# A change to a kernel

A Trainium2 kernel in raw Bass. Each change is traced through the code before it is run; then its result is given, and at the end why.

## The inputs

From the reference program:

~~~python
D_MODEL = 1024
BATCH = 1
SEQ = 1024
DEPTH = 1
DEC_BATCH = 8
DEC_SEQ = 1
PAST_LEN = 8192
PAGE_SIZE = 128
MIX_WIDTH = D_MODEL
SB_WIDTH = MIX_WIDTH // 2
SSM_WIDTH = MIX_WIDTH - SB_WIDTH
SB_HEAD_DIM = 64
SB_HEADS = SB_WIDTH // SB_HEAD_DIM
SB_BIAS_INIT = -8.0
SSM_GROUP = 16
SSM_GROUPS = SSM_WIDTH // SSM_GROUP
SSM_STATE = 64
D_FF = 2816
N_MEM = 256
X_HEADS = 4
X_HEAD_DIM = D_MODEL // X_HEADS
Q_BLOCK = 128
EPS = 1e-6
DT_MIN = 0.001
DT_MAX = 0.1
A_RE_CLIP = -1e-4
kernel_name = 'hymba_stickbreak_s5_macaron_step'
F32 = jnp.float32
~~~

The reference program's inputs, by name, type and shape:

~~~text
x_prompt: float32 [1, 1024, 1024]
x_sample: float32 [8, 1, 1024]
cache_k: float32 [1, 640, 128, 8, 64]
cache_v: float32 [1, 640, 128, 8, 64]
state_ssm_re: float32 [1, 8, 32, 64]
state_ssm_im: float32 [1, 8, 32, 64]
cache_mem_k: float32 [1, 8, 256, 4, 256]
cache_mem_v: float32 [1, 8, 256, 4, 256]
page_table: int32 [8, 64]
mem_prompt: float32 [1, 256, 1024]
g_ffn1: float32 [1, 1024]
w_ffn1_gate: float32 [1, 1024, 2816]
w_ffn1_up: float32 [1, 1024, 2816]
w_ffn1_down: float32 [1, 2816, 1024]
g_mix: float32 [1, 1024]
w_in: float32 [1, 1024, 2048]
sb_bias: float32 [1, 8]
ssm_a_re: float32 [1, 32, 64]
ssm_a_im: float32 [1, 32, 64]
ssm_log_dt: float32 [1, 32]
ssm_b_re: float32 [1, 32, 64, 16]
ssm_b_im: float32 [1, 32, 64, 16]
ssm_c_re: float32 [1, 32, 16, 64]
ssm_c_im: float32 [1, 32, 16, 64]
ssm_d: float32 [1, 512]
w_glu: float32 [1, 512, 512]
b_glu: float32 [1, 512]
g_sb_out: float32 [1, 512]
g_ssm_out: float32 [1, 512]
w_out: float32 [1, 1024, 1024]
g_xattn: float32 [1, 1024]
g_mem: float32 [1, 1024]
w_xq: float32 [1, 1024, 1024]
w_xk: float32 [1, 1024, 1024]
w_xv: float32 [1, 1024, 1024]
w_xo: float32 [1, 1024, 1024]
g_ffn2: float32 [1, 1024]
w_ffn2_gate: float32 [1, 1024, 2816]
w_ffn2_up: float32 [1, 1024, 2816]
w_ffn2_down: float32 [1, 2816, 1024]
g_final: float32 [1024]
~~~

## The kernel

This version passes the check below. Parts that the changes do not touch are left out, as marked.

~~~python
import math
from contextlib import ExitStack
import concourse.bass as bass
from concourse import mybir
from concourse.alu_op_type import AluOpType as ALU
F32 = mybir.dt.float32
F32R = mybir.dt.float32r
I32 = mybir.dt.int32
ACT = mybir.ActivationFunctionType
AX = mybir.AxisListType
ds = bass.ds
P = 128
# ... lines 13 to 15 left out
NS = 8
NT = NP + NS
D = 1024
# ... lines 19 to 26 left out
class Stream:
    def __init__(self, k, name, width=D):
        self.k, self.width = k, width
        self.landed = [k.sem(f"{name}_landed{r}") for r in range(RAW_RING)]
        self.hi_done = k.sem(f"{name}_hi_done")
        self.lo_done = k.sem(f"{name}_lo_done")
    def credits_dve(self, dve):
        dve.sem_inc(self.lo_done, RAW_RING)
    def load(self, eng, n, c, src, shape=None):
        eng.wait_ge(self.lo_done, n + 1)
        dst = self.k.raw[:, c % RAW_RING, 0:self.width]
        if shape:
            dst = dst.rearrange("p (k m) -> p k m", k=shape)
        eng.dma_start(dst, src).then_inc(self.landed[c % RAW_RING], 16)
# ... lines 41 to 66 left out
class Norm:
    def __init__(self, k, name, tiles, src, blocks, gain, hi, lo, square, tmp, root, aux, banks, first=None):
        self.first = first or (lambda t: 0)
        self.k, self.tiles, self.src, self.blocks, self.gain = k, tiles, src, blocks, gain
        self.hi, self.lo, self.square, self.tmp, self.root, self.aux, self.banks = hi, lo, square, tmp, root, aux, banks
        self.squared, self.summed, self.rooted, self.inverse, self.scaled, self.hi_done, self.lo_done = (
            k.sem(f"{name}_{s}") for s in ("squared", "summed", "rooted", "inverse", "scaled", "hi_done", "lo_done"))
# ... lines 74 to 143 left out
class Late:
    def __init__(self, k, name, tiles, src, gain, hi, lo, square, acc, root, mean, banks):
        self.k, self.tiles, self.src, self.gain = k, tiles, src, gain
        self.hi_, self.lo_, self.square_, self.acc, self.root, self.mean_, self.banks = hi, lo, square, acc, root, mean, banks
        self.hi_done, self.lo_done, self.squared, self.added, self.summed, self.averaged, self.rooted, self.inverse = (
            k.sem(f"{name}_{s}") for s in ("hi_done", "lo_done", "squared", "added", "summed", "averaged", "rooted", "inverse"))
# ... lines 150 to 152 left out
    def count(self):
# ... lines 154 to 207 left out
class Project:
    def __init__(self, k, name, count, src, hi, lo, tiles, banks, blocks=KD, late=None):
        self.k, self.count, self.src, self.hi_, self.lo_, self.late = k, count, src, hi, lo, late
        self.tiles, self.banks, self.blocks = tiles, banks, blocks
        self.w = Stream(k, name, blocks * P)
        self.summed = k.sem(f"{name}_summed")
        self.drained = k.sem(f"{name}_drained")
        assert 6 * len(tiles) % len(banks) == 0 and (count < 12 or count % 6 >= 3)
# ... lines 216 to 227 left out
    def credits_drain(self, eng):
        eng.sem_inc(self.drained, len(self.banks))
    def act(self, act, drain=None, ahead=True):
        T = len(self.tiles)
# ... lines 232 to 271 left out
        T = len(self.tiles)
# ... lines 273 to 285 left out
        T = len(self.tiles)
# ... lines 287 to 301 left out
        self.units(pe, step)
# ... lines 303 to 312 stand in the diff
    def chunks(self, t):
        span = NS * self.PERIOD
        return range(min(t, span) * NS * self.CHUNKS // span, min(t + 1, span) * NS * self.CHUNKS // span)
    def sample(self, t, after):
        b, rest = divmod(t - after + 1, self.PERIOD)
# ... lines 318 to 334 stand in the diff
        self.values = a["cache_v"].rearrange("g p n -> p g n")
        self.kt = k.at(f"{name}_kt", [P, self.KR, self.KC * 512])
        self.vt = k.at(f"{name}_vt", [P, self.VR, 512])
        self.q = k.at(f"{name}_q", [P, 512])
        self.z = k.at(f"{name}_z", [P, 512])
        self.zb = k.at(f"{name}_zb", [P, 512])
        self.e = k.at(f"{name}_e", [P, 512])
        self.w = k.at(f"{name}_w", [P, 512])
        self.mask = k.at(f"{name}_mask", [P, 512])
        self.own = k.at(f"{name}_own", [P, 512])
        self.later_sb = self.own
        self.tri = k.at(f"{name}_tri", [P, P])
        self.bias = k.at(f"{name}_bias", [P, NS])
        self.pages = k.at(f"{name}_pages", [1, NS * self.PAGES], I32)
        self.tables_in = k.sem(f"{name}_tables_in")
        self.consts = k.sem(f"{name}_consts")
        self.q_in = k.sem(f"{name}_q_in")
        self.k_in = [k.sem(f"{name}_k_in{r}") for r in range(self.KR)]
# ... lines 353 to 358 stand in the diff
        self.sums = k.sem(f"{name}_sums")
        self.later = k.sem(f"{name}_later")
        self.within = k.sem(f"{name}_within")
        self.logw = k.sem(f"{name}_logw")
        self.weighted = k.sem(f"{name}_w_done")
        self.v_used = k.sem(f"{name}_v_used")
        self.own_done = k.sem(f"{name}_own_done")
        self.columns_done = k.sem(f"{name}_columns")
        self.stored = k.sem(f"{name}_stored")
    def load_tables(self, sp):
        sp.dma_start(self.pages[:, :], self.k.a["page_table"].rearrange("b g -> (b g)").rearrange("(a n) -> a n", a=1)).then_inc(self.tables_in, 16)
        sp.dma_start(self.bias[:, :], self.k.a["sb_bias"].rearrange("(a n) -> a n", a=1).to_broadcast([P, NS])).then_inc(self.tables_in, 16)
        sp.wait_ge(self.tables_in, 32)
# ... lines 372 to 378 stand in the diff
            sp.dma_start(self.q[:, :], self.k.qs_dram[b:b + 1, :].to_broadcast([P, 512])).then_inc(self.q_in, 16)
        for j in range(self.KC):
            at = b * self.PAGES + c * self.KC + j
            page = sp.value_load(self.pages[0:1, at:at + 1], min_val=0, max_val=639)
            sp.dma_start(self.kt[:, n % self.KR, j * 512:(j + 1) * 512], self.keys[:, ds(page, 1), :]).then_inc(self.k_in[n % self.KR], 16)
    def prepare(self, pool):
        pool.memset(self.tri[:, :], 1.0).then_inc(self.consts, 1)
        pool.memset(self.mask[:, :], 1.0).then_inc(self.consts, 1)
        pool.wait_ge(self.consts, 2)
        pool.affine_select(out=self.tri[:, :], in_=self.tri[:, :], compare_op=ALU.is_ge, fill=0.0, base=0,
                           pattern=[[-1, P]], channel_multiplier=1).then_inc(self.consts, 1)
        for c in range(4):
            rows = self.mask[32 * c:32 * c + 32, :]
            pool.wait_ge(self.consts, 3 + 2 * c)
            pool.affine_select(out=rows, in_=rows, compare_op=ALU.is_ge, fill=0.0, base=512 * c,
                               pattern=[[1, 512]], channel_multiplier=-64).then_inc(self.consts, 1)
            pool.wait_ge(self.consts, 4 + 2 * c)
            pool.affine_select(out=rows, in_=rows, compare_op=ALU.is_ge, fill=0.0, base=63 - 512 * c,
                               pattern=[[-1, 512]], channel_multiplier=64).then_inc(self.consts, 1)
        pool.wait_ge(self.consts, 11)
        pool.wait_ge(self.tables_in, 32)
    def load_v(self, pool, n):
        if n >= self.VR:
            pool.wait_ge(self.v_used, n // 4 - self.VR // 4 + 1)
        page = pool.value_load(self.pages[0:1, n:n + 1], min_val=0, max_val=639)
        pool.dma_start(self.vt[:, n % self.VR], self.values[:, ds(page, 1), :]).then_inc(self.v_in[n % self.VR], 16)
    def score(self, v, n):
# ... lines 406 to 413 left out
        v.wait_ge(self.k_in[r], (n // self.KR + 1) * 32)
        v.tensor_tensor(keys, keys, q, ALU.mult).then_inc(self.k_times_q, 1)
    def score_heads(self, v, n):
        c, r = n % 32, n % self.KR
# ... lines 418 to 425 stand in the diff
        v.scalar_tensor_tensor(out=view(self.zb), in0=view(self.z), scalar=0.125,
                               in1=self.bias[:, :].rearrange("p (a h) -> p a h", a=1).to_broadcast([P, self.PAGES, NS]),
                               op0=ALU.mult, op1=ALU.add).then_inc(self.biased, 1)
    def softplus(self, v, b):
        v.wait_ge(self.kept, b * 3 + 3)
        v.scalar_tensor_tensor(out=self.e[:, :], in0=self.zb[:, :], scalar=0.0, in1=self.e[:, :], op0=ALU.max,
                               op1=ALU.add).then_inc(self.softplus_done, 1)
# ... lines 433 to 439 stand in the diff
            v.tensor_tensor_scan(self.later_sb[:, last - 8 + h::-8], self.k.ones[:, 0:self.PAGES - 1],
                                 self.k.ps[7][:, last + h:8 + h - 1:-8] if h else self.k.ps[7][:, last:7:-8],
# ... lines 442 to 448 left out
    def own_heads(self, v, b):
        v.wait_ge(self.v_used, (b + 1) * 16)
        v.wait_ge(self.logw, 2 * min(b + 2, NS))
        if b == 0:
            v.wait_ge(self.consts, 11)
        v.tensor_tensor(self.own[:, :], self.k.ps[6][:, :], self.mask[:, :], ALU.mult).then_inc(self.own_done, 1)
    def log_keep(self, act, b):
# ... lines 456 to 459 left out
        act.activation(self.e[:, :], self.zb[:, :], ACT.Abs).then_inc(self.kept, 1)
        act.wait_ge(self.kept, b * 3 + 1)
        act.activation(self.e[:, :], self.e[:, :], ACT.Exp, scale=-1.0).then_inc(self.kept, 1)
        act.wait_ge(self.kept, b * 3 + 2)
# ... lines 464 to 472 stand in the diff
                       ACT.Copy).then_inc(self.stored, 1)
    def page_sums(self, pe, b):
# ... lines 475 to 477 left out
        pe.matmul(self.k.ps[7][:, :], self.k.ones[:, :], self.e[:, :], start=True, stop=True).then_inc(self.sums, 1)
    def within_page(self, pe, b):
        if b == 0:
            pe.wait_ge(self.consts, 11)
        pe.wait_ge(self.later, b * 9 + 9)
        pe.matmul(self.k.ps[7][:, :], self.tri[:, :], self.e[:, :], start=True, stop=True).then_inc(self.within, 1)
    def weigh(self, pe, n):
        b, quad = divmod(n, 16)
        if quad == 0:
            pe.wait_ge(self.weighted, b + 1)
            if b:
                pe.wait_ge(self.stored, b)
        for c in range(4):
            p = n * 4 + c
            pe.wait_ge(self.v_in[p % self.VR], (p // self.VR + 1) * 16)
            i = pe.matmul(self.k.ps[6][32 * c:32 * c + 32, :], self.w[:, quad * 32:(quad + 1) * 32], self.vt[:, p % self.VR],
                          start=quad == 0, stop=quad == 15)
        i.then_inc(self.v_used, 1)
    def columns(self, pe, b):
        pe.wait_ge(self.own_done, b + 1)
        for j in range(4):
# ... lines 499 to 504 stand in the diff
        self.ctx = ExitStack()
        self.cursor = (nc.sbuf_base + 31) // 32 * 32
        self.persistent()
    def sem(self, name):
        return self.nc.alloc_semaphore(name=name)
    def at(self, name, shape, dt=F32):
# ... lines 511 to 516 left out
    def persistent(self):
# ... lines 518 to 525 left out
        self.ones = self.at("ones", [P, P])
        self.gains = self.at("gains", [P, 7, KD])
        self.b_glu = self.at("b_glu", [P, 4])
        self.osT = self.at("osT", [P, 4, NS])
        self.psum = self.ctx.enter_context(nc.psum_tensor("banks", [P, 8 * 512], F32))
        self.ps = [self.psum[:, b * 512:(b + 1) * 512] for b in range(8)]
        self.arena = self.cursor
        self.ssm_angle, self.ssm_ck, self.ssm_gt, self.ssm_rot, self.ssm_states = 13, 60, 66, 210, 28
        scratch = lambda name, shape: nc.dram_tensor(name, shape, F32).ap()
        self.ck_dram = [scratch(f"ck{i}_scratch", [P, 16 * 9 * 16]) for i in range(2)]
        self.gm_dram = [scratch(f"gm{i}_scratch", [P, 2048]) for i in range(2)]
        self.rot_dram = [scratch(f"rot{i}_scratch", [P, 2048]) for i in range(2)]
        self.kg_dram = scratch("kg_scratch", [16, 32 * P])
        self.smalls_dram = scratch("smalls_scratch", [P, 560])
# ... lines 540 to 545 stand in the diff
        T, L, C, G = 16, 8, 16, 32
        SAMPLES = KD * NS
# ... lines 548 to 575 left out
        rows = place("a_rows", [P, 4, P], 62)
# ... lines 577 to 607 left out
        at = {item: n for n, item in enumerate(order)}
# ... lines 609 to 621 left out
        with nc.Block() as block:
            @block.sync
            def _(sp):
                sp.dma_start(xs[:, :], a["x_sample"]).then_inc(q["x_in"], 16)
                for n in range(len(units)):
                    if n >= RING:
                        sp.wait_ge(q["used"], n - RING + 1)
# ... lines 629 to 640 left out
            def _(pool):
                pool.memset(self.ones[:, :], 1.0).then_inc(q["consts"], 1)
                pool.memset(self.ident[:, :], 0.0).then_inc(q["consts"], 1)
                pool.wait_ge(q["consts"], 2)
                pool.affine_select(out=self.ident[:, :], in_=self.ident[:, :], compare_op=ALU.not_equal,
                                   fill=1.0, base=0, pattern=[[-1, P]], channel_multiplier=1).then_inc(q["consts"], 1)
# ... lines 647 to 677 left out
            def _(act):
# ... lines 679 to 703 left out
                def squares(tb):
                    act.wait_ge(xp_in[tb % 4], 16 * (tb // 4 + 1))
                    for h in range(2):
# ... lines 707 to 709 left out
                        act.activation(unused[:, :], xp[:, tb % 4, h * 512:(h + 1) * 512], ACT.Square,
                                       accum_out=ss[:, tb, h:h + 1]).then_inc(q["p_squared"], 1)
# ... lines 712 to 774 left out
            def _(v):
# ... lines 776 to 940 left out
                def normed(t):
                    part = slice(t * 512, (t + 1) * 512)
# ... lines 943 to 964 left out
            def _(pe):
# ... lines 966 to 1039 left out
                for n in range(NFF):
# ... lines 1041 to 1047 left out
                    i.then_inc(q["used"], 1)
# ... lines 1049 to 1075 left out
                for c in range(8):
# ... lines 1077 to 1083 left out
                    i.then_inc(q["used"], 1)
# ... lines 1085 to 1087 left out
    def ffn1(self):
        nc, a, ps = self.nc, self.a, self.ps
        self.cursor = self.arena
        name, tiles, gate, up, down = "ffn", PROMPT_TILES, a["w_ffn1_gate"], a["w_ffn1_up"], a["w_ffn1_down"]
        T, N, GROUPS, DOWNS, DR = 2, NP, FF // 256, 2 * KD, 2
        plan = Timetable()
# ... lines 1094 to 1122 left out
        with nc.Block() as block:
            @block.sync
            def _(sp):
                def load(n):
                    if n < GROUPS * 6:
                        src, parts = weight_unit(n)
                        w.load(sp, n, n % 6, src, parts)
# ... lines 1130 to 1134 left out
                for t in ticks:
                    for n in split_in(t):
                        load(n + RAW_RING)
                    for n in plan.chunks(t):
                        if n + d.KR < NS * plan.CHUNKS:
                            d.load_k(sp, n + d.KR)
            @block.gpsimd
            def _(pool):
# ... lines 1143 to 1149 stand in the diff
            @block.scalar
            def _(act):
# ... lines 1152 to 1154 left out
                def hi(n, free, used):
# ... lines 1156 to 1161 left out
                def g_hi_tile(i, f, t):
                    act.wait_ge(g_done, i * (2 * T) + (f * T + t + 1 + T))
                    act.wait_ge(down_ps, i * DOWNS + 1)
                    act.activation(ghi[:, f, t * 512:(t + 1) * 512], gt[:, t], ACT.Copy).then_inc(g_hi, 1)
                def beside(t):
                    if (b := plan.sample(t, plan.KEEP)) is not None:
# ... lines 1168 to 1174 stand in the diff
                    base = i * (2 * T)
                    if at == 0:
# ... lines 1177 to 1179 left out
                    elif at == 1:
# ... lines 1181 to 1191 left out
                    elif at == 6:
                        silu_tile(i, 1, 1)
                        hi(i * 6 + 5, gate_ps, base + 2 * T)
                    elif at == 7:
                        g_hi_tile(i, 1, 0)
                    elif at == 8:
# ... lines 1198 to 1203 stand in the diff
            def _(v):
                w.credits_dve(v)
                v.sem_inc(g_done, T)
                v.sem_inc(g_lo, T)
# ... lines 1208 to 1215 left out
                def g_lo_tile(i, f, t):
                    v.wait_ge(g_hi, i * (2 * T) + (f * T + t + 1))
                    part = slice(t * 512, (t + 1) * 512)
                    v.tensor_tensor(glo[:, f, part], gt[:, t], ghi[:, f, part].bitcast(F32), ALU.subtract).then_inc(g_lo, 1)
                def beside(t):
                    if (b := plan.sample(t, plan.SOFT)) is not None:
                        d.softplus(v, b)
                    if (b := plan.sample(t, plan.LATER)) is not None:
# ... lines 1224 to 1230 stand in the diff
                    x = self.xT[:, k, tile * 512:(tile + 1) * 512]
                    v.wait_ge(down_ps, i * DOWNS + (m + 2))
                    v.scalar_tensor_tensor(out=x, in0=ps[DOWN[m % DR]], scalar=0.5, in1=x, op0=ALU.mult,
                                           op1=ALU.add).then_inc(drained, 1)
                for t in ticks:
                    i, at = divmod(t, plan.PER_GROUP)
                    chunks = iter(plan.chunks(t))
                    tiles_down = iter(range(4 * (at - 8), 4 * (at - 7)) if at >= 8 else ())
                    def drain_next():
                        m = next(tiles_down, None)
                        if m is not None:
                            drain(i, m)
                    def score_next():
                        n = next(chunks, None)
# ... lines 1245 to 1251 stand in the diff
                    elif at in (7, 8):
                        g_tile(i, 1, at - 7)
# ... lines 1254 to 1270 left out
            def _(pe):
                pe.sem_inc(down_ps, 1)
                def unit_tile(i, c, t):
# ... lines 1274 to 1278 left out
                    for k in range(KD):
                        last = three_passes(pe, ps[bank], self.whi[c % 3][:, k * P:(k + 1) * P],
                                            self.wlo[c % 3][:, k * P:(k + 1) * P], hhi[:, k, t * 512:(t + 1) * 512],
                                            hlo[:, k, t * 512:(t + 1) * 512], k == 0, k == KD - 1)
                    last.then_inc(up_ps if is_up else gate_ps, 1)
# ... lines 1284 to 1295 left out
                    j.then_inc(down_ps, 1)
# ... lines 1297 to 1303 stand in the diff
                    if (b := plan.sample(t, plan.TRI)) is not None:
                        d.within_page(pe, b)
                for t in ticks:
                    i, at = divmod(t, plan.PER_GROUP)
# ... lines 1308 to 1315 left out
    def ffn(self, name, tiles, gate, up, down, gain):
        nc, a, ps = self.nc, self.a, self.ps
        self.cursor = self.arena
        T = len(tiles)
# ... lines 1320 to 1361 left out
        with nc.Block() as block:
# ... lines 1363 to 1484 left out
            def _(pe):
                pe.sem_inc(down_ps, 1)
                def unit(i, c):
                    f, is_up = divmod(c, 2)
                    w.ready(pe, i * 6 + c)
                    for t, (t0, n) in enumerate(tiles):
                        pe.wait_ge(up_r if is_up else gate_r, i * (2 * T) + (f * T + t + 1))
                        bank = (UP if is_up else GATE)[t]
                        for k in range(KD):
                            if isinstance(i, int) and i == 0 and c == 0:
                                late.operand(pe, t, k)
                            last = three_passes(pe, ps[bank][:, 0:n], self.whi[c % 3][:, k * P:(k + 1) * P],
# ... lines 1497 to 1550 left out
    def attention(self):
        nc, a, o, ps = self.nc, self.a, self.o, self.ps
# ... lines 1553 to 1570 left out
        S = {n: self.sem(f"at_{n}") for n in names}
        stores = [self.sem(f"at_stores{r}") for r in range(2)]
        def chunks(s):
            n = (s % BLOCKS + 1) * P
            return [(n0, min(n, n0 + HALF)) for n0 in range(0, n, HALF)]
# ... lines 1576 to 1588 left out
        with nc.Block() as block:
# ... lines 1590 to 1599 left out
            def _(pool):
                pool.memset(hide[:, :], 0.0).then_inc(S["consts"], 1)
                pool.wait_ge(S["consts"], 1)
                pool.affine_select(out=hide[:, :], in_=hide[:, :], compare_op=ALU.is_gt, fill=MASKED, base=0,
                                   pattern=[[-1, P]], channel_multiplier=1).then_inc(S["consts"], 1)
                pool.memset(keep[:, :, :, EDGE:EDGE + 4], 1.0).then_inc(S["edges"], 1)
            @block.scalar
            def _(act):
# ... lines 1608 to 1628 left out
                def take(item):
                    n = number[item]
                    act.wait_ge(S["turned"], n + 1)
                    if item[0] == "rows":
# ... lines 1633 to 1637 left out
                        rows = (ktm, vtm)[which]
# ... lines 1639 to 1664 left out
            def _(v):
                v.wait_ge(S["edges"], 1)
                for s in range(STEPS):
                    t, n = s % SLOTS, chunks(s)[-1][1]
                    m = first_chunk[s + 1]
                    for h in range(2):
                        v.wait_ge(S["kept"], 2 * m - 1 + h)
                        back = keep[:, t, h, NP - 1:(NP - n - 1 if n < NP else None):-1]
                        v.tensor_tensor_scan(back, back, back, 1.0, ALU.mult, ALU.min).then_inc(S["scanned"], 1)
                    for h in range(2):
                        v.wait_ge(S["chance"], 2 * m - 1 + h)
                        v.wait_ge(S["scanned"], 2 * s + h + 1)
                        v.tensor_tensor(w[:, t, h, 0:n], w[:, t, h, 0:n], keep[:, t, h, NP - n + 1:NP + 1],
                                        ALU.mult).then_inc(S["weighted"], 1)
            @block.tensor
            def _(pe):
                def scores(s, c):
# ... lines 1682 to 1684 left out
                    last = n1 == (qb + 1) * P
                    if m >= 2:
                        pe.wait_ge(S["chance"], 2 * (m - 1))
                    for h in range(2):
                        rows = slice(h * 64, h * 64 + 64)
# ... lines 1690 to 1696 left out
                def turn(item):
                    n = number[item]
                    if n >= 2:
# ... lines 1700 to 1702 left out
                        else:
                            pe.wait_ge(S["taken"], sum(x[0] == "turn" for x in items[:n - 1]))
# ... lines 1705 to 1709 left out
                    else:
                        _, s, h, c = item
                        n0, n1 = chunks(s)[c]
                        pe.wait_ge(S["weighted"], 2 * s + h + 1)
# ... lines 1714 to 1717 left out
                def values(s):
# ... lines 1719 to 1723 left out
                    pe.wait_ge(S["taken"], sum(x[0] == "turn" for x in items[:number[of_step(s)[-1]] + 1]))
# ... lines 1725 to 1730 left out
                pe.wait_ge(S["consts"], 4)
# ... lines 1732 to 1744 left out
    def ssm(self):
        nc, a, o, ps = self.nc, self.a, self.o, self.ps
        T, L, C, G = 16, 8, 16, 32
        XW, SW = P + 40, P + 1
        place = self.place
# ... lines 1750 to 1760 left out
        pw = smalls[:, 0:288].rearrange("p (i k t) -> p i k t", i=2, k=L + 1)
        m8 = smalls[:, 288:304]
# ... lines 1763 to 1775 stand in the diff
                 "split_lo", "gated")
        q = {n: self.sem(f"s_{n}") for n in names}
        groups_of = lambda i: slice(i // 2 * 8 + i % 2, i // 2 * 8 + 8, 2)
        quads, kinds = 0, {}
        for kind, n in (("U", 8), ("X", 11), ("gsum", 16), ("final", 1), ("y", 8), ("ysample", 8), ("turn", 9)):
            kinds[kind] = quads
            quads += n
# ... lines 1783 to 1788 stand in the diff
                for i in range(2):
                    sp.dma_start(gm[i][:, :, :].rearrange("p t n -> p (t n)"), self.gm_dram[i]).then_inc(q["gm_in"], 16)
# ... lines 1791 to 1794 left out
                    sp.dma_start(ck[i][:, :, :, :].rearrange("p t k c -> p (t k c)"), self.ck_dram[i]).then_inc(q["ck_in"], 16)
                sp.wait_ge(q["cleared"], 2)
# ... lines 1797 to 1802 stand in the diff
                for j, dst in enumerate(("ssm_re_sample", "ssm_im_sample")):
                    sp.dma_start(o[dst].rearrange("b (t x) -> (b t) x", x=P), srows[:, 2 + j]).then_inc(q["ystores"], 16)
                sp.wait_ge(q["taken"], kinds["turn"])
                glu.sp(sp)
                sp.wait_ge(q["ystores"], 64)
            @block.gpsimd
# ... lines 1809 to 1814 stand in the diff
                def take(kind, i, out, in_, func=ACT.Copy, last=True, **kw):
                    act.wait_ge(q["quad"], kinds[kind] + i + 1)
                    ins = act.activation(out, in_, func, **kw)
                    if last:
# ... lines 1819 to 1826 left out
                for i in range(16):
# ... lines 1828 to 1830 left out
                    take("gsum", i, gsm[:, :, i], b[:, :, XW - NS:XW])
                take("final", 0, srows[0:T, 0:2].rearrange("p i x -> p (i x)"), bank("final", 0)[0:T, 0:2 * P], last=False)
                take("final", 0, srows[:, 2:4].rearrange("p i x -> p (i x)"), bank("final", 0)[:, 2 * P:4 * P])
                for i in range(8):
                    take("y", i, yg[:, :, :].rearrange("p l (g c) -> p g l c", c=C)[:, groups_of(i)],
                         bank("y", i).rearrange("p (g l c) -> p g l c", g=4, l=L), ACT.Gelu_apprx_tanh)
# ... lines 1837 to 1842 stand in the diff
                act.wait_ge(q["taken"], kinds["turn"] + 9)
                act.wait_ge(q["ystores"], 64)
                act.activation(ghi[:, :, :], gT[:, :, :], ACT.Copy).then_inc(q["split_hi"], 1)
# ... lines 1846 to 1854 left out
            def _(v):
# ... lines 1856 to 1878 left out
                v.wait_ge(q["taken"], kinds["gsum"] + 16)
# ... lines 1880 to 1900 left out
                    tt(sn[:, i], sn[:, i], gsm[:, i].rearrange("p t b -> p b t"), ALU.add)
# ... lines 1902 to 1907 stand in the diff
                def gated(n, c, tt_, t0, size, bank_):
# ... lines 1909 to 1914 left out
            def _(pe):
                def quad(kind, i):
# ... lines 1917 to 1920 left out
                def done(ins):
                    ins.then_inc(q["quad"], 1)
# ... lines 1923 to 1928 left out
                pe.wait_ge(q["taken"], kinds["X"])
# ... lines 1930 to 1937 left out
                pe.wait_ge(q["taken"], kinds["gsum"])
                pe.wait_ge(q["gm_in"], 32)
                for t_ in range(T):
                    b = quad("gsum", t_)
                    for j in range(2):
# ... lines 1943 to 1948 stand in the diff
                    turn(b[0:T, i * P:(i + 1) * P], sn[:, 2 + i, 0], self.ident[:, :])
# ... lines 1950 to 1954 left out
                for kind in ("y", "ysample"):
                    for i in range(8):
                        b = quad(kind, i)
                        for m in range(4):
# ... lines 1959 to 1968 left out
                            mm(out, x, toep[:, g, 0:steps * C], start=True, stop=False)
# ... lines 1970 to 1975 stand in the diff
                    for m in range(4):
                        ins = turn(b[:, m * P:(m + 1) * P], yg[:, l, m * P:(m + 1) * P], self.ident[:, :])
                    done(ins)
                b = quad("turn", 8)
# ... lines 1980 to 1982 left out
                pe.wait_ge(q["taken"], kinds["turn"] + 9)
                pe.wait_ge(q["split_lo"], 1)
                glu.pe(pe)
    def place(self, name, shape, kb, dt=F32, ring=False):
        off = (self.ring_start if ring else self.arena) + int(kb * 1024) // 32 * 32
        size = 4
        for n in shape[1:]:
            size *= n
        assert off + size <= (self.ring_end if ring else self.nc.sbuf_usable_end), name
        return self.nc.alloc_sbuf_tensor_at(name, shape, dt, offset=off)
    def memory(self):
        nc, a, o, ps = self.nc, self.a, self.o, self.ps
        NM = 256
        place = self.place
        rows = place("m_rows", [P, 2, D], 0)
# ... lines 1998 to 2013 left out
        with nc.Block() as block:
            @block.sync
            def _(sp):
                sp.dma_start(rows[:, :, :], a["mem_prompt"].rearrange("(b p) n -> p b n", p=P)).then_inc(rows_in, 16)
# ... lines 2018 to 2023 left out
            def _(act):
                proj.credits_drain(act)
                proj.act_ahead(act)
                for i in range(4):
                    act.wait_ge(mT_ps, i + 1)
                    act.activation(mT[:, 2 * i:2 * i + 2].rearrange("p k n -> p (k n)"), ps[4 + i], ACT.Copy).then_inc(mT_sb, 1)
                act.wait_ge(mT_sb, 4)
                norm.act(act)
                def drain(n, c, t, t0, size, bank):
                    dst = (self.mkT, mvT)[c % 2]
                    act.activation(dst[:, ds(proj.half, 1), :], ps[bank][:, 0:size].rearrange("p (a n) -> p a n", a=1),
                                   ACT.Copy).then_inc(proj.drained, 1)
                proj.act(act, drain, ahead=False)
                for i in range(8):
                    act.wait_ge(turned, i + 1)
                    j, b, half = i // 4, i // 2 % 2, i % 2
                    act.activation((mk, self.mv)[j][:, b, half * 512:(half + 1) * 512], ps[4 + i % 4], ACT.Copy).then_inc(out_sb, 1)
# ... lines 2041 to 2101 left out
        place = self.place
# ... lines 2103 to 2117 left out
        nc, a, place = self.nc, self.a, self.place
# ... lines 2119 to 2147 left out
    def cross(self):
        nc, a, ps, place = self.nc, self.a, self.ps, self.place
# ... lines 2150 to 2162 left out
        mask = place("c_mask", [32, D], 137.5)
# ... lines 2164 to 2170 left out
        with nc.Block() as block:
            @block.sync
            def _(sp):
                def load(n):
                    if n >= 4:
                        if n - 4 < NS:
                            sp.wait_ge(q["reduced"], n - 3)
                        else:
                            sp.wait_ge(q["v_used"], n - 4 - NS + 1)
                    src = a["cache_mem_k" if n < NS else "cache_mem_v"][n % NS].rearrange("(b p) n -> p b n", p=P)
                    sp.dma_start(cache[:, n % 4], src).then_inc(cache_in[n % 4], 16)
# ... lines 2182 to 2194 left out
            def _(pool):
# ... lines 2196 to 2199 left out
                pool.affine_select(out=m3, in_=m3, compare_op=ALU.is_ge, fill=0.0, base=0, pattern=[[-8, HEADS], [0, NM]],
                                   channel_multiplier=1).then_inc(q["consts"], 1)
                pool.wait_ge(q["consts"], 3)
                pool.affine_select(out=m3, in_=m3, compare_op=ALU.is_ge, fill=0.0, base=7, pattern=[[8, HEADS], [0, NM]],
                                   channel_multiplier=-1).then_inc(q["consts"], 1)
# ... lines 2205 to 2211 left out
            def _(act):
# ... lines 2213 to 2236 left out
                act.activation(sp_[:, :], ps[0][0:32, 0:NM], ACT.Exp, bias=smx[:, 0:1], scale=SCALE,
                               accum_out=smx[:, 1:2]).then_inc(q["s_exp"], 1)
# ... lines 2239 to 2242 left out
                v.tensor_reduce(sel[:, :], self.ident[0:32, 0:32].rearrange("p (h b) -> p b h", b=NS), AX.X, ALU.add).then_inc(q["kept"], 1)
# ... lines 2244 to 2278 left out
                v.tensor_tensor(masked[:, :], self.psum[0:32, 1024:2048], mask[:, :], ALU.mult).then_inc(q["kept"], 1)
# ... lines 2280 to 2338 left out
        nc, o, ps, place = self.nc, self.o, self.ps, self.place
# ... lines 2340 to 2344 left out
        rows = place("y_rows", [P, 4, D], 50)
# ... lines 2346 to 2348 left out
        stored = [self.sem(f"y_stored{r}") for r in range(4)]
        count = lambda b: P if b < 8 else NS
# ... lines 2351 to 2425 left out
    for name, shape, _ in _OUTS:
# ... lines 2427 to 2430 left out
~~~

## The check

Each version is built for the chip and then run in the instruction-level simulator with its race detector on. The run must end, and the outputs must be finite and agree with the reference within bounds. A version can fail by a data race, a semaphore race, a deadlock, NaN or inf, wrong values, a read of memory that it has not written, or a refusal by the build. The simulator fills memory that was never written with NaN and refuses most reads of bytes that still belong to an earlier tile.

## Change 1, to the kernel above

~~~diff
--- before.py
+++ after.py
@@ -303,10 +303,11 @@
 class Timetable:
     PER_GROUP = 12
     TICKS = 132
-    PERIOD = 14
+    PERIOD = 15
     CHUNKS = 32
     QUADS = 16
-    V_TICKS = 12
+    V_TICKS = 13
+    WEIGHED_HERE = 6
     KEEP, SOFT, SUMS, LATER, TRI, LOGW, WEIGH, VALUES = range(1, 9)
     OWN = COLUMNS = VALUES + V_TICKS
     STORE = OWN + 1
@@ -318,17 +319,27 @@
         return b - 1 if rest == 0 and 1 <= b <= NS else None
     def quads(self, t):
         b, at = divmod(t - self.VALUES - (self.PERIOD - 1), self.PERIOD)
-        if not (0 <= b < NS and at < self.V_TICKS):
+        if not (0 <= b < self.WEIGHED_HERE and at < self.V_TICKS):
             return range(0)
         return range(b * self.QUADS + at * self.QUADS // self.V_TICKS,
                      b * self.QUADS + (at + 1) * self.QUADS // self.V_TICKS)
+    def weighed(self, t, after):
+        b = self.sample(t, after)
+        return None if b is None or b >= self.WEIGHED_HERE else b
     def quads_before(self, t):
         return sum(len(self.quads(x)) for x in range(t))
 class Decode:
     PAGES = 64
     KC = 2
-    KR = 4
+    KR = 5
     VR = 8
+    @staticmethod
+    def on_act(n):
+        return n % 3 == 2
+    def sums_before(self, n, on_act):
+        return sum(self.on_act(m) == on_act for m in range(n))
+    def wait_scored(self, eng, n):
+        eng.wait_ge(self.scored_act if self.on_act(n) else self.scored, self.sums_before(n + 1, self.on_act(n)))
     def __init__(self, k, name):
         self.k, a = k, k.a
         self.keys = a["cache_k"].rearrange("g p n -> p g n")
@@ -353,6 +364,7 @@
         self.v_in = [k.sem(f"{name}_v_in{r}") for r in range(self.VR)]
         self.k_times_q = k.sem(f"{name}_k_times_q")
         self.scored = k.sem(f"{name}_scored")
+        self.scored_act = k.sem(f"{name}_scored_act")
         self.biased = k.sem(f"{name}_biased")
         self.kept = k.sem(f"{name}_kept")
         self.softplus_done = k.sem(f"{name}_softplus")
@@ -372,7 +384,7 @@
     def load_k(self, sp, n):
         b, c = divmod(n, 32)
         if n >= self.KR:
-            sp.wait_ge(self.scored, n - self.KR + 1)
+            self.wait_scored(sp, n - self.KR)
         if c == 0:
             if b:
                 sp.wait_ge(self.k_times_q, n)
@@ -418,8 +430,16 @@
         v.wait_ge(self.k_times_q, n + 1)
         v.tensor_reduce(self.z[:, c * 16:(c + 1) * 16], self.kt[:, r].rearrange("p (h d) -> p h d", d=64), AX.X,
                         ALU.add).then_inc(self.scored, 1)
+    def score_heads_act(self, act, n):
+        c, r = n % 32, n % self.KR
+        act.wait_ge(self.k_times_q, n + 1)
+        for h in range(16):
+            part = self.kt[:, r, h * 64:(h + 1) * 64]
+            i = act.activation(part, part, ACT.Copy, accum_out=self.z[:, c * 16 + h:c * 16 + h + 1])
+        i.then_inc(self.scored_act, 1)
     def add_bias(self, v, b):
-        v.wait_ge(self.scored, b * 32 + 32)
+        for last in (b * 32 + 29, b * 32 + 30, b * 32 + 31):
+            self.wait_scored(v, last)
         if b:
             v.wait_ge(self.weighted, b)
         view = lambda t: t[:, :].rearrange("p (g h) -> p g h", h=NS)
@@ -433,7 +453,7 @@
     def later_pages(self, v, b):
         v.wait_ge(self.sums, b + 1)
         if b >= 2:
-            v.wait_ge(self.columns_done, b - 1)
+            v.wait_ge(self.columns_done, min(b - 1, Timetable.WEIGHED_HERE))
         last = 8 * (self.PAGES - 1)
         v.memset(self.later_sb[:, last:], 0.0).then_inc(self.later, 1)
         for h in range(NS):
@@ -464,9 +484,15 @@
         act.activation(self.e[:, :], self.e[:, :], ACT.Ln, bias=1.0).then_inc(self.kept, 1)
     def weights(self, act, b):
         act.wait_ge(self.logw, b * 2 + 2)
-        if b:
+        kept = b - Timetable.WEIGHED_HERE
+        if kept > 0:
+            act.wait_ge(self.k.weights_kept, 16 * kept)
+        elif b:
             act.wait_ge(self.v_used, b * 16)
         act.activation(self.w[:, :], self.zb[:, :], ACT.Exp).then_inc(self.weighted, 1)
+        if kept >= 0:
+            act.wait_ge(self.weighted, b + 1)
+            act.dma_start(self.k.ws_dram[kept], self.w[:, :]).then_inc(self.k.weights_kept, 16)
     def store(self, act, b):
         act.wait_ge(self.columns_done, b + 1)
         act.activation(self.k.osT[:, :, b:b + 1], self.k.ps[6][:, 0:4].rearrange("p (k a) -> p k a", a=1),
@@ -499,6 +525,63 @@
             i = pe.matmul(self.k.ps[6][:, j:j + 1], self.own[:, j * P:(j + 1) * P], self.k.ones[:, 0:1],
                           start=True, stop=True)
         i.then_inc(self.columns_done, 1)
+class Values:
+    VR = 8
+    FIRST = Timetable.WEIGHED_HERE
+    COUNT = NS - FIRST
+    BANKS = (6, 7)
+    def __init__(self, k, vt, w, own, mask, pages):
+        self.k, self.vt, self.w, self.own, self.mask, self.pages = k, vt, w, own, mask, pages
+        self.values = k.a["cache_v"].rearrange("g p n -> p g n")
+        self.pages_in, self.weights_in, self.consts, self.v_used, self.own_done, self.columns_done, self.stored = (
+            k.sem(f"late_v_{s}") for s in ("pages_in", "weights_in", "consts", "used", "own_done", "columns", "stored"))
+        self.v_in = [k.sem(f"late_v_in{r}") for r in range(self.VR)]
+    def load_pages(self, sp):
+        sp.dma_start(self.pages[:, :], self.k.a["page_table"][self.FIRST:NS].rearrange("b g -> (b g)").rearrange("(a n) -> a n", a=1)).then_inc(self.pages_in, 16)
+    def load_weights(self, sp):
+        sp.wait_ge(self.k.weights_kept, 16 * self.COUNT)
+        for b in range(self.COUNT):
+            sp.dma_start(self.w[:, b], self.k.ws_dram[b]).then_inc(self.weights_in, 16)
+    def prepare(self, pool):
+        pool.memset(self.mask[:, :], 1.0).then_inc(self.consts, 1)
+        for c in range(4):
+            rows = self.mask[32 * c:32 * c + 32, :]
+            pool.wait_ge(self.consts, 1 + 2 * c)
+            pool.affine_select(out=rows, in_=rows, compare_op=ALU.is_ge, fill=0.0, base=512 * c,
+                               pattern=[[1, 512]], channel_multiplier=-64).then_inc(self.consts, 1)
+            pool.wait_ge(self.consts, 2 + 2 * c)
+            pool.affine_select(out=rows, in_=rows, compare_op=ALU.is_ge, fill=0.0, base=63 - 512 * c,
+                               pattern=[[-1, 512]], channel_multiplier=64).then_inc(self.consts, 1)
+        pool.wait_ge(self.pages_in, 16)
+    def load(self, pool, n):
+        if n >= self.VR:
+            pool.wait_ge(self.v_used, n // 4 - self.VR // 4 + 1)
+        page = pool.value_load(self.pages[0:1, n:n + 1], min_val=0, max_val=639)
+        pool.dma_start(self.vt[:, n % self.VR], self.values[:, ds(page, 1), :]).then_inc(self.v_in[n % self.VR], 16)
+    def weigh(self, pe, n):
+        b, quad = divmod(n, 16)
+        if n == 0:
+            pe.wait_ge(self.weights_in, 16 * self.COUNT)
+        for c in range(4):
+            p = n * 4 + c
+            pe.wait_ge(self.v_in[p % self.VR], (p // self.VR + 1) * 16)
+            i = pe.matmul(self.k.ps[self.BANKS[b]][32 * c:32 * c + 32, :], self.w[:, b, quad * 32:(quad + 1) * 32],
+                          self.vt[:, p % self.VR], start=quad == 0, stop=quad == 15)
+        i.then_inc(self.v_used, 1)
+    def own_heads(self, v, b):
+        v.wait_ge(self.consts, 9)
+        v.wait_ge(self.v_used, (b + 1) * 16)
+        v.tensor_tensor(self.own[:, b], self.k.ps[self.BANKS[b]], self.mask[:, :], ALU.mult).then_inc(self.own_done, 1)
+    def columns(self, pe, b):
+        pe.wait_ge(self.own_done, b + 1)
+        for j in range(4):
+            i = pe.matmul(self.k.ps[self.BANKS[b]][:, j:j + 1], self.own[:, b, j * P:(j + 1) * P], self.k.ones[:, 0:1],
+                          start=True, stop=True)
+        i.then_inc(self.columns_done, 1)
+    def store(self, act, b):
+        act.wait_ge(self.columns_done, b + 1)
+        act.activation(self.k.osT[:, :, self.FIRST + b:self.FIRST + b + 1],
+                       self.k.ps[self.BANKS[b]][:, 0:4].rearrange("p (k a) -> p k a", a=1), ACT.Copy).then_inc(self.stored, 1)
 class Kernel:
     def __init__(self, nc, a, o):
         self.nc, self.a, self.o = nc, a, o
@@ -540,6 +623,8 @@
         self.qs_dram = nc.dram_tensor("qs_scratch", [NS, 512], F32).ap()
         self.xq_dram = nc.dram_tensor("xq_scratch", [NS, D], F32).ap()
         self.us_dram = nc.dram_tensor("us_scratch", [NS, 512], F32).ap()
+        self.ws_dram = [scratch(f"ws{b}_scratch", [P, 512]) for b in range(NS - Timetable.WEIGHED_HERE)]
+        self.weights_kept = self.sem("weights_kept")
     def samples_ahead(self):
         nc, a, o, ps, place = self.nc, self.a, self.o, self.ps, self.place
         CH, RING, NFF, FB = 256, 5, FF // 256, FF // P
@@ -1143,7 +1228,7 @@
                 d.prepare(pool)
                 begun = 0
                 for t in ticks:
-                    until = min(4 * plan.quads_before(t) + d.VR, NS * d.PAGES)
+                    until = min(4 * plan.quads_before(t) + d.VR, plan.WEIGHED_HERE * d.PAGES)
                     for n in range(begun, until if t >= plan.PERIOD + 2 else 0):
                         d.load_v(pool, n)
                         begun = n + 1
@@ -1168,7 +1253,7 @@
                         d.log_keep(act, b)
                     if (b := plan.sample(t, plan.WEIGH)) is not None:
                         d.weights(act, b)
-                    if (b := plan.sample(t, plan.STORE)) is not None:
+                    if (b := plan.weighed(t, plan.STORE)) is not None:
                         d.store(act, b)
                 for t in ticks:
                     i, at = divmod(t, plan.PER_GROUP)
@@ -1198,6 +1283,9 @@
                         hi(i * 6 + 6, up_ps, base + 2 * T)
                         g_hi_tile(i, 1, 1)
                     beside(t)
+                    for n in plan.chunks(t):
+                        if d.on_act(n):
+                            d.score_heads_act(act, n)
                 for t in range(plan.TICKS, plan.TICKS + plan.PERIOD):
                     beside(t)
             @block.vector
@@ -1224,7 +1312,7 @@
                         d.later_pages(v, b)
                     if (b := plan.sample(t, plan.LOGW)) is not None:
                         d.log_weights(v, b)
-                    if (b := plan.sample(t, plan.OWN)) is not None:
+                    if (b := plan.weighed(t, plan.OWN)) is not None:
                         d.own_heads(v, b)
                 def drain(i, m):
                     tile, k = divmod(m, KD)
@@ -1245,7 +1333,8 @@
                         if n is not None:
                             d.score(v, n)
                             drain_next()
-                            d.score_heads(v, n)
+                            if not d.on_act(n):
+                                d.score_heads(v, n)
                             drain_next()
                     if at in (3, 4):
                         g_tile(i, 0, at - 3)
@@ -1297,7 +1386,7 @@
                 def beside(t):
                     for n in plan.quads(t):
                         d.weigh(pe, n)
-                    if (b := plan.sample(t, plan.COLUMNS)) is not None:
+                    if (b := plan.weighed(t, plan.COLUMNS)) is not None:
                         d.columns(pe, b)
                     if (b := plan.sample(t, plan.SUMS)) is not None:
                         d.page_sums(pe, b)
@@ -1763,13 +1852,16 @@
         s0 = smalls[:, 304:560].rearrange("p (i b t) -> p i b t", i=2, b=NS)
         X = place("s_X", [P, G, XW], 0, ring=True)
         t = [place(f"s_t{i}", [P, T * P], at) for i, at in enumerate((16, 24, 48, 56))]
-        S = [place("s_S0", [P, T, SW], 33), place("s_S1", [P, T, SW], 22, ring=True)]
+        S = [place("s_S0", [P, T, SW], 33), place("s_S1", [P, T, SW], 21, ring=True)]
         yg = place("s_yg", [P, L, 512], 0)
         gT = place("s_gT", [P, 4, NT], 16)
         ghi = place("s_ghi", [P, 4, NT], 33, F32R)
         glo = place("s_glo", [P, 4, NT], 81, F32R)
         self.ossm = place("ossm", [P, 4, NT], 125.5)
         sig = place("s_sig", [P, 2, 344], 50)
+        late_v = Values(self, place("s_vt", [P, Values.VR, 512], 99), place("s_vw", [P, Values.COUNT, 512], 41.25),
+                        place("s_vown", [P, Values.COUNT, 512], 56), place("s_vmask", [P, 512], 29.25, ring=True),
+                        place("s_vpages", [1, Values.COUNT * 64], 80.125, I32))
         glu = Project(self, "glu", 4, lambda n, c, half: a["w_glu"].rearrange("(k p) n -> p k n", p=P)[:, :, n * P:(n + 1) * P],
                       ghi, glo, ALL_TILES, [0, 1, 2, 3, 4, 5], blocks=4)
         names = ("gm_in", "rot_in", "ck_in", "smalls_in", "u_in", "toep_in", "cleared", "quad", "taken", "v", "ystores", "split_hi",
@@ -1783,6 +1875,7 @@
         with nc.Block() as block:
             @block.sync
             def _(sp):
+                late_v.load_pages(sp)
                 sp.wait_ge(q["cleared"], 1)
                 sp.dma_start(Us[0:NS, :, 0], self.us_dram.rearrange("b (g c) -> b g c", c=C)).then_inc(q["u_in"], 16)
                 sp.dma_start(Us[32:32 + NS, :, L - 1], self.us_dram.rearrange("b (g c) -> b g c", c=C)).then_inc(q["u_in"], 16)
@@ -1797,6 +1890,8 @@
                 taps = self.kg_dram.rearrange("c (g n) -> c g n", g=G)
                 for l in range(L):
                     sp.dma_start(toep[l * C:(l + 1) * C, :, l * C:P], taps[:, :, 0:(L - l) * C]).then_inc(q["toep_in"], 16)
+                sp.wait_ge(q["quad"], kinds["gsum"])
+                late_v.load_weights(sp)
                 sp.wait_ge(q["taken"], kinds["final"] + 1)
                 for j, dst in enumerate(("ssm_re_prompt", "ssm_im_prompt")):
                     sp.dma_start(o[dst].rearrange("g p -> (g p)").rearrange("(r x) -> r x", x=P), srows[0:T, j]).then_inc(q["ystores"], 16)
@@ -1809,6 +1904,10 @@
             def _(pool):
                 pool.memset(Us[:, :, :], 0.0).then_inc(q["cleared"], 1)
                 pool.memset(toep[:, :, :], 0.0).then_inc(q["cleared"], 1)
+                late_v.prepare(pool)
+                pool.wait_ge(q["quad"], kinds["final"])
+                for n in range(Values.COUNT * 64):
+                    late_v.load(pool, n)
             @block.scalar
             def _(act):
                 glu.credits_drain(act)
@@ -1837,6 +1936,8 @@
                 for i in range(8):
                     take("ysample", i, ys[:, :].rearrange("p (g c) -> p g c", c=C)[:, groups_of(i)],
                          bank("ysample", i)[0:NS].rearrange("p (g n) -> p g n", g=4)[:, :, 0:C], ACT.Gelu_apprx_tanh)
+                for b in range(Values.COUNT):
+                    late_v.store(act, b)
                 for i in range(8):
                     take("turn", i, gT[:, :, i:NP:L], bank("turn", i).rearrange("p (k n) -> p k n", k=4))
                 take("turn", 8, gT[:, :, NP:NT], bank("turn", 8)[:, 0:4 * NS].rearrange("p (k n) -> p k n", k=4))
@@ -1902,6 +2003,8 @@
                 for i in range(2):
                     step(v.tensor_copy(sn[:, 2 + i, 0], S[i][:, :, P:P + 1].rearrange("p t a -> p (t a)")))
                 assert n_v[0] == self.ssm_states, n_v[0]
+                for b in range(Values.COUNT):
+                    late_v.own_heads(v, b)
                 v.wait_ge(q["split_hi"], 1)
                 v.tensor_tensor(glo[:, :, :], gT[:, :, :], ghi[:, :, :].bitcast(F32), ALU.subtract).then_inc(q["split_lo"], 1)
                 glu.dve_ahead(v)
@@ -1943,6 +2046,13 @@
                         for e in range(2):
                             ins = mm(b[e * 64:e * 64 + 64, j * XW:(j + 1) * XW], gm[j][:, t_, e * 64:e * 64 + 64], X[:, 2 * t_ + e], start=True, stop=True)
                     done(ins)
+                quads_of_values = iter(range(Values.COUNT * 16))
+                def weigh(count):
+                    for _ in range(count):
+                        n = next(quads_of_values, None)
+                        if n is not None:
+                            late_v.weigh(pe, n)
+                weigh(14)
                 pe.wait_ge(q["v"], self.ssm_states)
                 b = quad("final", 0)
                 for i in range(2):
@@ -1970,6 +2080,9 @@
                             for j in range(2):
                                 ins = mm(out, s[j], ck[j][r, t_, 1:steps + 1].rearrange("p k c -> p (k c)"), start=False, stop=j == 1)
                         done(ins)
+                        weigh(2)
+                for b in range(Values.COUNT):
+                    late_v.columns(pe, b)
                 pe.wait_ge(q["taken"], kinds["turn"])
                 for l in range(8):
                     b = quad("turn", l)
~~~

### Trace

1. Hunks in order.
- Timetable: `PERIOD` 15, `V_TICKS` 13, `WEIGHED_HERE` 6, `quads` cut to six samples, new `weighed`.
- Decode: `KR` 5, so `kt` and `k_in` gain a slot. New `scored_act`. `load_k` and `add_bias` wait through `wait_scored`, and chunks with n % 3 == 2 are reduced on ScalarE.
- `later_pages`: a `min`. `weights`: samples 6 and 7 go to `ws_dram`, counted by `weights_kept`.
- `Values`: PSUM banks 6 and 7, buffers `vt`, `w`, `own`, `mask`, `pages`, fifteen semaphores.
- Kernel: two DRAM scratches and one semaphore.
- ffn1: Pool limit 384 pages, STORE/OWN/COLUMNS through `weighed`, chunk reductions on ACT.
- ssm: `s_S1` moves from 22 to 21 KiB in the ring; five placements; added work on SP, Pool, ACT, DVE and PE.

2. Does the timetable finish? `chunks` spans 120 ticks: tick 0 gives 0..1, tick 14 gives 29..31, tick 15 gives 32..33, tick 119 ends at 255. At most three per tick, as at period 14. Weights for sample b run at t = 15b+21, quads at 15b+22..15b+34, OWN and COLUMNS at 15b+35, STORE at 15b+36. For b=5 these are 96, 97..109, 110 and 111. The last WEIGH, b=7, is at 126, below 132.

3. Are quads and their neighbours ordered? Sample 1 weights come at t=36; they wait `v_used` 16, and sample 0 ends its quads at 34. Sample 1 quad 0 at 37 waits `stored` 1, issued at 36 after the weights. `own_heads(5)` waits `logw` 14, and `log_weights(6)` precedes it in DVE's tick 110. `later_pages(7)` waits `columns_done` min(6, 6)=6, which the six `columns` calls supply. Closed.

4. Is `w` overwritten while a store reads it? For b=6, kept=0, so `elif b` waits `v_used` 96 = 6·16, exactly the quads left. ACT waits `weighted` 7 and starts the DMA. For b=7 it waits `weights_kept` 16 before writing `w`. Only one transfer is outstanding, so 16 cannot be met by a later DMA. `load_weights` waits for 32.

5. Do the split score counts protect `kt`? `load_k(5)` waits for chunk 0 on `scored` ≥ 1; `load_k(7)` waits for chunk 2 on `scored_act` ≥ 1. A middle one, n=37, waits for chunk 32 on ACT: chunks 2,5,…,32 are 11. The last load, 255, waits for chunk 250, 250 % 3 = 1, on DVE. Each counter is raised by one engine in chunk order. `k_in[r]` receives 32 per reuse, matching `(n // self.KR + 1) * 32`.

6. Does ACT write `z` while DVE reads it? Sample 1 begins with chunk 32, which is on ACT in tick 15. ACT first runs `beside(15)`, whose `log_keep(0)` reads `zb`; its waits are in left-out lines. Also, `score_heads_act` waits `k_times_q` 33. The printed order supports DVE's earlier bias read preceding its score of 32, although the call of `add_bias` is left out. In the other direction, chunks 29, 30 and 31 cover all residues, so `add_bias(0)` waits for the last reduction of each engine.

7. Is one increment after sixteen activations enough? The Trainium skill describes ScalarE as strict FIFO. The sixteen write disjoint `z` columns and in-place `kt` parts, and the increment is on the last. Copy with an accumulator output in SBUF is an operation the skill describes. Legal.

8. Can ACT and DVE block each other? ACT's chunks are last in its tick, after the hi and g_hi work DVE wants in that tick. DVE raises `k_times_q` in the same tick. `add_bias` at tick 14 needs chunk 29, which ACT reaches after tick 14's ordinary work. SP blocks at `load_k(32)`, issued for chunk 27 in tick 13, until score 31 in tick 14; keys up to 31 are already loaded. No printed cycle appears.

9. Do V loads agree? ffn1 stops at 384 pages = 96 quads. In ssm, 128 pages use 32 quads. Page 8 waits `v_used` 1; page 64 waits 15; page 127 waits 30, which frees page 119 in quad 29. PE does 14 quads, then 2 after each of 16 outputs, reaching 32 after the ninth. Mask semaphore: 1 + 8 = 9, as waited.

10. Does the new ssm work cycle? Pool waits `quad` 8+11+16=35, raised before `weigh(14)`. SP waits 19 before the weights. DVE reaches `own_heads` after the scan, which does not wait for the weighing. PE's `columns` wait for DVE, and ACT stores after all ysample takes. PE's turns follow. No cycle.

11. Do banks collide? Sample 6 uses bank 6, sample 7 bank 7. `own_heads(0)` reads bank 6 only after quad 16, while PE writes bank 7. `columns` waits `own_done`; `store` waits `columns_done`. The banks that `quad` rotates through are in left-out lines.

12. Do the placements overlap live data? `s_S0` is 16·129·4 = 8256 bytes, ending at 41.0625 KiB, before `s_vw` at 41.25. `ghi` (33 to 49.125) later covers `s_vw`, but ACT writes it after nine turns that PE issues after all weighing. `s_vown` lies on t[3], a scan temporary; `own_heads` first waits `v_used` 16, which PE reaches only after its wait for `ssm_states`. `s_vpages` ends at 80.625, before `glo` at 81. `s_vt` spans 99 to 115. The Pool wait on quad 35 suits a buffer dead after gsum, but its former occupant is left out.

13. Ring: `s_S1` spans 21 to 29.0625, `s_vmask` 29.25 to 31.25. Does the glu weight stream overwrite the mask? SP's glu loads wait `taken` ≥ `kinds["turn"]`, which does not order DVE's `own_heads(1)`. If `raw` covers that range, this is a race; if hi or lo buffers do, ACT's stores and DVE's wait for `split_hi` precede their writes. The layout and the point of glu's credits are left out, so this stays possible only.

14. Is `osT` complete? Columns 6 and 7 are now written in ssm; its readers are left out. Semaphores grow by 18, and one `kt` slot adds 4 KiB; neither total can be formed.

15. No certain fault emerges. The riskiest new access is ACT's write of `z` and `kt`, ordered by `act.wait_ge(self.k_times_q, n + 1)` and `wait_scored`. The mask in the ring is the main possible race, followed by space and hidden banks. The forecast is a pass.

Verdict before the run: it passes the check (chance of passing: 68 in 100).

### Result

The version failed with a data race.

~~~text
RaceCondition: Single-core race (core 0)
WRITE(at_v_rows_24574) without proper synchronization with prior op READ(ffn_w_1787) that updates weights_kept to 32, but this WRITE only waited on weights_kept >= 16. The prior op is SDMA packets on HWDGE queue of Activation (qActDynamicHW) engines 0,1,2,3,4,5,6,7,8,9,10,11,12,13,14,15 (#11 on engine 0).
Prior Instruction I-17144 : ACT DMACopy wait:S[ffn_w_done]>=8 out=[dt.float32@ws1_scratch_set:[[512, 128], [1, 512]]] in=[dt.float32@ffn_w_1787_set:[[512, 128], [1, 512]]] queue=qActDynamicHW mode=Copy oob_is_err=True cce_op=AluOpType.bypass single_packet=False ant_dge_precooked=True  update:S[weights_kept]+=16
Current Instruction I-24625 : ACT Activation wait:S[at_turned]>=4 out=[dt.float32@at_v_rows_24574_set+512:[[2048, 128], [1, 512]]] in=[dt.float32@banks_set+2560:[[4096, 128], [1, 512]], 0, 1, 0] func=ActivationFunctionType.Copy  update:S[at_v_rows]++1
~~~

## Trying a fix

The message sets ACT's write of `at_v_rows_24574`, I-24625, against the read of `ffn_w_1787` by ACT's own DMA into `ws1_scratch`, I-17144. Attention evidently reuses those bytes. `weights(7)` has kept=1: it waits `weights_kept` for 16, the first transfer, then starts the second, which raises the count to 32. ACT never waits for 32 in `ffn1`; the only wait for it, `load_weights`, comes in the later `ssm` block. Finishing the issue of a DMA does not finish its read. The changed `act.dma_start(self.k.ws_dram[kept], self.w[:, :])` set this off. A repair can hold the end of `ffn1` until both reads finish. One wait after ACT's last `beside` covers every later user, likely through the block's closing synchronisation; a wait in attention would guard only one buffer.

~~~diff
--- before.py
+++ after.py
@@ -1289,4 +1289,5 @@
                 for t in range(plan.TICKS, plan.TICKS + plan.PERIOD):
                     beside(t)
+                act.wait_ge(self.weights_kept, 16 * (NS - plan.WEIGHED_HERE))
             @block.vector
             def _(v):
~~~

Two transfers give 2·16=32, exactly the count now awaited, and both are issued by ACT before the wait, so it cannot block on a later instruction. Attention's writes then follow the second read. No memory or semaphore is added. The remaining risk is a fault hidden behind this one: `s_vmask` in the ring may share bytes with the glu weight stream, and former occupants of the `Values` buffers are left out. A pass is more likely than not. Chance of passing: 77 in 100.

The patched version passed the check.

The run confirms the fault and the wait as its cure; the patched version was not run on a chip. ACT gives up leaving `ffn1` while the second copy is in flight. "would guard only one buffer" is false: put before ACT's first write in attention, the wait would order ACT's later writes too, though not by itself other engines'. The block's closing synchronisation is a guess. The check reported no other fault in the patched version.

## Why change 1 failed

The rule comes from the message: a later write by a compute engine to the bytes a DMA reads must be ordered after that DMA's completion, even when the same engine issued it. The Trainium skill's page "DMA: Bandwidth & Descriptors" agrees that only the full count shows a transfer has finished.

Before the change PE alone read `w`, and ACT's `store(7)` waited `columns_done`, reached through `own_done` and `v_used`.

On a chip the order is missing too, but the copy starts near tick 126 of 132 and would probably finish long before attention writes (not run), so harm is unclear.

The trace in hindsight. Step 4 went wrong. It asked whether `w` is overwritten while a store reads it, checked sample 6 against sample 7, and closed with "`load_weights` waits for 32." That wait stands on SP in a later block and protects the reader of `ws_dram`. The step did not ask who next writes the bytes of the source `w`.

The printed code hinted at the gap: `ffn1` sets `self.cursor = self.arena`, the base from which `place` also starts. Where attention places `at_v_rows` is left out; that it shares bytes with `w` is known from the message. Step 12 examined overlaps only among the ssm buffers.

Step 13's possible race on the mask is not touched by the added wait, and the patched version passed, so the check does not support that suspicion. Step 15 was wrong with step 4: it found no certain fault, called the mask the main possible race and forecast a pass. The tick counts of step 2 and the page waits of step 9 hold on a recount.

To carry over. When a change adds a DMA that reads a buffer, find what orders its read before the next write to those bytes, in a later phase too. A wait on another engine in a later phase, meant for the destination, need not cover the source.
